# A change to a kernel

A Trainium2 kernel in raw Bass. Each change is traced through the code before it is run; then its result is given, and at the end why.

## The inputs

From the reference program:

~~~python
D_MODEL = 1024
BATCH = 1
SEQ = 512
DEPTH = 1
CHUNK = 64
HEAD_DIM = 64
N_HEADS_SB = 4
N_HEADS_CH = 8
CONV_CH = 256
CONV_WIDTH = 3
N_PREV_CHUNKS = 8
BAND = (N_PREV_CHUNKS + 1) * CHUNK
REL_CLIP = 128
Q_BLOCK = 128
D_SB = N_HEADS_SB * HEAD_DIM
D_CH = N_HEADS_CH * HEAD_DIM
D_MIX = D_SB + D_CH + CONV_CH
D_IN = 3 * D_SB + 3 * D_CH + 3 * CONV_CH
N_OUT_GROUPS = D_MIX // HEAD_DIM
D_FF = ((8 * D_MODEL // 3 + 255) // 256) * 256
EPS = 1e-6
CONV_CH_2 = D_MODEL
CONV_WIDTH_2 = 31
N_Q_HEADS = 16
N_KV_HEADS = 2
GROUP = N_Q_HEADS // N_KV_HEADS
ATTN_W = N_Q_HEADS * HEAD_DIM
KV_W = N_KV_HEADS * HEAD_DIM
WINDOW = 128
BLOCK = 128
ROPE_THETA = 10000.0
PEER_HEADS = 8
N_KEYS = 128
N_EXPERTS = N_KEYS * N_KEYS
PEER_DKEY = 256
PEER_DHALF = PEER_DKEY // 2
PEER_TOPK = 16
PEER_CHUNK = 128
IN_COLS = 2 * CONV_CH_2 + ATTN_W + 2 * KV_W + 2 * D_MODEL
NEG = -1e30
_drawn_inputs = setup_inputs
def setup_inputs(seed=0):
    out = dict(first_inputs(seed))
    for name, value in second_inputs(seed + 1).items():
        if name != "x":
            out[name + "_2"] = value
    return out
def setup_inputs(seed=0):
    import zlib
    import numpy as np
    out = dict(_drawn_inputs(seed))
    spreads = {}
    factors = {'q_norm_w': 4.404,
     'k_norm_w': 5.506,
     'out_norm_w': 3.567,
     'ffn_norm_w': 4.873,
     'norm1_g_2': 8.0,
     'b_in_2': 8.0,
     'conv_b_2': 64.0,
     'conv_ln_g_2': 64.0,
     'conv_ln_b_2': 64.0,
     'attn_sinks_2': 200.0,
     'norm2_g_2': 64.0,
     'final_g_2': 23.037}
    for name, (base, spread) in spreads.items():
        noise = np.random.default_rng([zlib.crc32(name.encode()), seed]).standard_normal(out[name].shape)
        drawn = base * np.exp(spread * noise) if base else spread * noise
        out[name] = __import__('jax').numpy.asarray(drawn.astype(out[name].dtype))
    for name, factor in factors.items():
        out[name] = (out[name] * factor).astype(out[name].dtype)
    return out
~~~

## The kernel

This version passes the check below. Parts that the changes do not touch are left out, as marked.

~~~python
from contextlib import ExitStack
import concourse.bass as bass
import numpy as np
from concourse import mybir
F32 = mybir.dt.float32
F32R = mybir.dt.float32r
BF16 = mybir.dt.bfloat16
F16 = mybir.dt.float16
I32 = mybir.dt.int32
U32 = mybir.dt.uint32
ALU = mybir.AluOpType
ACT = mybir.ActivationFunctionType
AX_X = mybir.AxisListType.X
P = 128
S = 512
# ... lines 16 to 127 left out
def build(nc, ins, out):
    with ExitStack() as ctx:
# ... lines 130 to 132 left out
        def sem(name):
            if name not in sems:
                sems[name] = ctx.enter_context(nc.semaphore(name))
            return sems[name]
# ... lines 137 to 155 left out
        z1 = esb("z1", [P, Z1_TILES, S], stack=one)
# ... lines 157 to 160 left out
        ab = esb("ab", [P, NT, S], stack=one)
        cvst0 = esb("cvst0", [P, NT, P], stack=one)
        cstat = esb("cstat", [P, 3, 8], stack=one)
        cvst = (cvst0, vst[:, 0, :, :])
        csc = (z1[:, 0:2, :], z1[:, 2:4, :], ab[:, 0:2, :])
# ... lines 166 to 383 left out
        def _(act):
# ... lines 385 to 466 left out
            def sb_logs(n):
                for a in range(NT + 2):
                    if a < NT:
# ... lines 470 to 473 left out
                        act.activation(ab[:, b, 0:w], ps[:, b, 0:w], ACT.Abs).then_inc(sem("sb_abs"), 1)
                    if 0 <= a - 1 < NT:
                        b, w, i = NT - a, a * P, 4 * n + a
                        act.wait_ge(sem("sb_abs"), i)
                        act.activation(ab[:, b, 0:w], ab[:, b, 0:w], ACT.Exp, scale=-1.0).then_inc(sem("sb_e"), 1)
                    if a >= 2:
                        b, w, i = NT + 1 - a, (a - 1) * P, 4 * n + a - 1
                        act.wait_ge(sem("sb_e"), i)
                        act.activation(ab[:, b, 0:w], ab[:, b, 0:w], ACT.Ln, bias=v("one")).then_inc(sem("sb_l"), 1)
            def sb_weights(n):
                for a in range(NT):
                    b, w, i = NT - 1 - a, (a + 1) * P, 4 * n + a + 1
                    act.wait_ge(sem("sb_cum"), i)
                    act.activation(ab[:, b, 0:w], ps[:, b, 0:w], ACT.Exp).then_inc(sem("sb_w0"), 1)
# ... lines 488 to 514 left out
            def weights(n):
                r, w = n % 3, (n % NT + 1) * P
                act.wait_ge(sem("ch_m"), n + 1)
                for e in range(2):
                    act.activation(csc[r][:, e, 0:w], csc[r][:, e, 0:w], ACT.Exp, bias=cstat[:, r, e:e + 1],
                                   accum_out=cstat[:, r, 2 + e:3 + e]).then_inc(sem("ch_e"), 1)
# ... lines 521 to 594 left out
            def exps(n):
# ... lines 596 to 599 left out
                for e in range(2):
                    act.activation(spr[:, n % 2, e, c:], ps[:, 3 + n % 2, 2 * P * e + c:2 * P * e + 2 * P], ACT.Exp,
                                   bias=st[:, 2 + e:3 + e], scale=SCALE, accum_out=st[:, 6 + e:7 + e]
# ... lines 603 to 801 left out
        def _(pe):
# ... lines 803 to 905 left out
            def sb_values(n):
# ... lines 907 to 913 left out
                for b in range(NT):
                    last = nc.tensor.matmul(ps[h, 4, b * P:S], vst[:, p, b, h], ab[:, b, 0:S - b * P],
# ... lines 916 to 942 left out
                    pe.wait_ge(sem("ch_s"), n)
# ... lines 944 to 948 left out
            def turn(n):
# ... lines 950 to 952 left out
                for e in range(2):
                    for b in range(n % NT + 1):
                        last = nc.tensor.transpose(ps[:, 2 + e, b * P:b * P + P], csc[n % 3][:, e, b * P:b * P + P], ident)
# ... lines 956 to 1271 left out
        def _(dve):
# ... lines 1273 to 1304 left out
            def weight_low(g):
                dve.wait_ge(sem("w_hi"), g + 1)
                dve.tensor_tensor(wl[:, g % 2, :], raw[:, g % 2, :], wh[:, g % 2, :].bitcast(F32), ALU.subtract
                                  ).then_inc(sem("w_lo"), 1)
# ... lines 1309 to 1314 left out
            for k in range(KD):
                x_low(0, k)
                if k == 0:
                    first_low(0)
                if k == 2:
                    first_low(1)
            weight_low(1)
            for k in range(KD):
                x_sum(0, k)
            weight_low(2)
            dve.wait_ge(sem("nm_rs"), 1)
            def z1_tile(t):
                tile_done(dve, "in1", t // 2, t % 2)
                z, bank = ORDER1[t], IN1_BANKS[t]
                if z in range(QA, QA + SB_PAIRS):
                    dve.scalar_tensor_tensor(z1[:, z, :], ps[:, bank, :], SCALE, rs, ALU.mult, ALU.mult
                                             ).then_inc(sem("ev_in1"), 1)
                else:
                    dve.tensor_tensor(z1[:, z, :], ps[:, bank, :], rs, ALU.mult).then_inc(sem("ev_in1"), 1)
            for t in range(4):
                z1_tile(t)
            weight_low(3)
            for t in (4, 5):
                z1_tile(t)
            def softplus(n):
                for a in range(NT + 1):
                    if a < NT:
                        b, w, i = NT - 1 - a, (a + 1) * P, NT * n + a + 1
                        dve.wait_ge(sem("sb_l"), i)
                        dve.scalar_tensor_tensor(spl[:, b, 0:w], ps[:, b, 0:w], 0.0, ab[:, b, 0:w], ALU.max, ALU.add
                                                 ).then_inc(sem("sb_sp0"), 1)
                    if a:
                        b, i = NT - a, NT * n + a
                        dve.wait_ge(sem("sb_sp0"), i)
                        dve.tensor_tensor(spl[:, b, 0:P], spl[:, b, 0:P], upper, ALU.mult).then_inc(sem("sb_sp"), 1)
            def masked(n):
                for a in range(NT):
                    b = NT - 1 - a
                    dve.wait_ge(sem("sb_w0"), NT * n + a + 1)
                    dve.scalar_tensor_tensor(ab[:, b, 0:P], ab[:, b, 0:P], 3.0e38, upper, ALU.min, ALU.mult
                                             ).then_inc(sem("sb_w"), 1)
            def head_normed(z):
                m = HEAD_NORMS[z]
                dve.wait_ge(sem("hn_rs"), m + 1)
                dve.scalar_tensor_tensor(z1[:, z, :], z1[:, z, :], v("qn" if z < KB else "kn"), hn[:, m % 2, :], ALU.mult,
                                         ALU.mult).then_inc(sem("hn_ap"), 1)
            def group_normed(j):
                m = GROUP_NORMS[j]
                dve.wait_ge(sem("hn_rs"), m + 1)
                dve.scalar_tensor_tensor(yT[:, j, :], yT[:, j, :], v("out_norm", j), hn[:, m % 2, :], ALU.mult,
                                         ALU.mult).then_inc(sem("hn_ap"), 1)
            softplus(0)
            z1_tile(6)
            masked(0)
            weight_low(4)
            softplus(1)
            z1_tile(7)
            masked(1)
            z1_tile(8)
            weight_low(5)
            softplus(2)
            head_normed(QB)
            z1_tile(9)
            masked(2)
            head_normed(KB)
            z1_tile(10)
            weight_low(6)
            softplus(3)
            z1_tile(11)
            masked(3)
            head_normed(QB + 1)
            z1_tile(12)
            weight_low(7)
            dve.wait_ge(sem("bt_ready"), 1)
            def shifted(n):
                p, i, r = n // NT, n % NT, n % 3
                w = (i + 1) * P
                dve.wait_ge(sem("ch_sc"), n + 1)
                if n >= 3:
                    dve.wait_ge(sem("ch_t"), n - 2)
# ... lines 1395 to 1400 stand in the diff
                dve.wait_ge(sem("ch_e"), 2 * n + 2)
                dve.reciprocal(cstat[:, r, 4:6], cstat[:, r, 2:4]).then_inc(sem("ch_r"), 1)
                dve.wait_ge(sem("ch_r"), n + 1)
                for e in range(2):
                    dve.tensor_scalar(csc[r][:, e, 0:w], csc[r][:, e, 0:w], cstat[:, r, 4 + e:5 + e], None, ALU.mult
                                      ).then_inc(sem("ch_p"), 1)
            def conv_part(c, a, b):
                y, hc = yT[:, SB_PAIRS + CH_PAIRS + c, :], z1[:, GC + c, :]
                for op in range(a, b):
                    if op == 0:
                        dve.wait_ge(sem("ev_in1"), done_in1(XC + c))
                        dve.tensor_tensor(hc, hc, z1[:, XC + c, :], ALU.mult).then_inc(sem("cv_1"), 1)
                    elif op == 1:
                        dve.wait_ge(sem("cv_1"), 4 * c + 1)
                        dve.tensor_scalar(y, hc, v("conv", 3 * c + 2), None, ALU.mult).then_inc(sem("cv_1"), 1)
                    elif op < 4:
                        back = op - 1
                        dve.wait_ge(sem("cv_1"), 4 * c + op)
                        dve.scalar_tensor_tensor(y[:, back:S], hc[:, 0:S - back], v("conv", 3 * c + 2 - back), y[:, back:S],
                                                 ALU.mult, ALU.add).then_inc(sem("cv_1"), 1)
                    else:
                        dve.wait_ge(sem("cv_1"), 4 * c + op)
                        dve.tensor_tensor(y, y, z1[:, GB + c, :], ALU.mult).then_inc(sem("cv_y"), 1)
            groups_split = 0
            def group_low(j):
                nonlocal groups_split
                groups_split += 1
                dve.wait_ge(sem("sp_h"), SPLIT["gr"] + groups_split)
                dve.tensor_tensor(gl[:, j, :], yT[:, j, :], gh[:, j, :].bitcast(F32), ALU.subtract).then_inc(sem("sp_l"), 1)
            g = 8
            for n in range(CH_BEATS):
                if 0 <= n - 1 < CH_STEPS:
                    shifted(n - 1)
                if 0 <= n - 2 < CH_STEPS:
                    divided(n - 2)
                if n == 0:
                    head_normed(KB + 1)
                if n - 2 in HEAD_BEAT:
                    head_normed(HEAD_BEAT[n - 2])
                if n - 2 in GROUP_BEAT:
                    group_normed(GROUP_BEAT[n - 2])
                if n:
                    for t in tiles_done_in(n - 1):
                        z1_tile(t)
                if n >= 2 and any(t % 2 for t in tiles_done_in(n - 2)):
                    weight_low(g)
                    g += 1
                if n in CONV_BEAT:
                    conv_part(*CONV_BEAT[n])
                if n in SPLIT_BEAT:
                    if n >= CH_STEPS:
                        dve.wait_ge(sem("cv_y"), 1)
# ... lines 1453 to 1462 stand in the diff
            group_low(7)
            add_to_x("out1", 1)
            dve.wait_ge(sem("nm_rs"), 2)
            with dve.Fori(0, FF_TILES // 2) as i:
                for q in range(2):
                    if q:
                        dve.wait_ge(sem("w_used"), i * 2 + (FIRST["ffn"] + 3))
                    else:
                        dve.wait_ge(sem("half_mm"), i * 2 + (HALVES["ffn"] + 1))
                    dve.wait_ge(sem("ffn_u"), i * 2 + (q + 1))
                    dve.tensor_tensor(sg[:, q, :], ps[:, q, :], rs, ALU.mult).then_inc(sem("ffn_g"), 1)
                for q in range(2):
                    if q:
                        dve.wait_ge(sem("w_used"), i * 2 + (FIRST["ffn"] + 4))
                    else:
                        dve.wait_ge(sem("half_mm"), i * 2 + (HALVES["ffn"] + 2))
                    dve.wait_ge(sem("hid_l"), i * 2 + (q + 1))
                    dve.tensor_tensor(hid[:, q, :], ps[:, 2 + q, :], rs, ALU.mult).then_inc(sem("ffn_um"), 1)
                for q in range(2):
                    dve.wait_ge(sem("ffn_s"), i * 2 + (q + 1))
                    dve.wait_ge(sem("ffn_um"), i * 2 + (q + 3))
                    dve.tensor_tensor(hid[:, q, :], hid[:, q, :], sg[:, q, :], ALU.mult).then_inc(sem("ffn_u"), 1)
            dve.wait_ge(sem("pos_loaded"), 16)
            two_pi = 2.0 * np.pi
            part1 = 6.28125
            part2 = float((np.array([two_pi - part1], np.float32).view(np.uint32) & np.uint32(0xFFFFF000))
                          .view(np.float32)[0])
            part3 = float(np.float32(two_pi - part1 - part2))
            to_whole = 1.5 * 2.0 ** 23
            limit = 3.1415925
            whole, angle = sqb[:, 0, :], sqb[:, 1, :]
            dve.wait_ge(sem("hid_l"), FF_TILES + 2)
            chain(dve.tensor_copy(angle, angles_in))
            chain(dve.tensor_scalar(angle, angle, v("inv"), None, ALU.mult))
            for q, shift in ((0, np.pi / 2), (1, 0.0)):
                a = angles[:, q, :]
                chain(dve.tensor_scalar(whole, angle, 1.0 / two_pi, shift / two_pi, ALU.mult, ALU.add))
                chain(dve.tensor_scalar(whole, whole, to_whole, None, ALU.add))
                chain(dve.tensor_scalar(whole, whole, -to_whole, None, ALU.add))
                chain(dve.scalar_tensor_tensor(a, whole, -part1, angle, ALU.mult, ALU.add))
                chain(dve.scalar_tensor_tensor(a, whole, -part2, a, ALU.mult, ALU.add))
                chain(dve.scalar_tensor_tensor(a, whole, -part3, a, ALU.mult, ALU.add))
                chain(dve.tensor_scalar(a, a, float(shift), limit, ALU.add, ALU.min))
                chain(dve.tensor_scalar(a, a, -limit, None, ALU.max))
            dve.sem_inc(sem("rp_a"), 1)
            for k in range(KD):
                if k < KD - 1:
                    dve.wait_ge(sem("down_sum"), k + 1)
                else:
                    dve.wait_ge(sem("w_used"), FIRST["in2"] + 2)
                dve.tensor_tensor(xT[:, k, :], xT[:, k, :], ps[:, k, :], ALU.add).then_inc(sem("x_tile"), 1)
                if k == 0:
                    dve.wait_ge(sem("w_lo"), FIRST["in2"] + 2)
                    weight_low(FIRST["in2"])
                else:
                    x_low(2, k - 1)
            x_low(2, KD - 1)
            weight_low(FIRST["in2"] + 1)
            for k in range(KD):
                x_sum(2, k)
            dve.tensor_scalar(nsink[:, :], v("sinks", 0, 2 * SWA_PAIRS), -1.0, None, ALU.mult).then_inc(sem("ns"), 1)
            conv_steps = TAPS + 1
            conv_done = 0
            def conv_step(n):
                i, m, q = n // (2 * conv_steps), n // 2 % conv_steps, n % 2
                j = 2 * i + q
                acc, u = u_tile(GATE + j), u_tile(VAL + j)
                if m == 0:
                    if q == 0:
                        dve.wait_ge(sem("ev_in2"), ORDER2.index(GATE + 2 * i + 1) + 1)
                    dve.tensor_tensor(u, u, acc, ALU.mult).then_inc(sem(f"cv2_{q}"), 1)
                    return
                back = m - 1
                w = v("conv2", j * TAPS + (TAPS - 1 - back))
                dve.wait_ge(sem(f"cv2_{q}"), i * TAPS + m)
                if back == 0:
                    dve.tensor_scalar(acc, u, w, v("conv2_b", j), ALU.mult, ALU.add).then_inc(sem(f"cv2_{q}"), 1)
                else:
                    dve.scalar_tensor_tensor(acc[:, back:S], u[:, 0:S - back], w, acc[:, back:S], ALU.mult, ALU.add
                                             ).then_inc(sem("cv2_y" if m == TAPS else f"cv2_{q}"), 1)
# ... lines 1543 to 1604 left out
            for t in range(4, Z2_TILES + 1):
# ... lines 1606 to 1612 left out
                if t % 2 == 0 and t < Z2_TILES:
                    weight_low(g0 + t // 2 + 1)
# ... lines 1615 to 1630 left out
            weight_low(g0 + 1)
# ... lines 1632 to 1635 left out
            weight_low(g0 + 2)
# ... lines 1637 to 1653 left out
            weight_low(g0 + 3)
# ... lines 1655 to 1662 left out
            weight_low(g0 + 4)
            for j in range(KD):
# ... lines 1665 to 1671 left out
                if j == 5:
                    weight_low(g0 + 5)
# ... lines 1674 to 1902 left out
~~~

## The check

Each version is built for the chip and then run in the instruction-level simulator with its race detector on. The run must end, and the outputs must be finite and agree with the reference within bounds. A version can fail by a data race, a semaphore race, a deadlock, NaN or inf, wrong values, a read of memory that it has not written, or a refusal by the build. The simulator fills memory that was never written with NaN and refuses most reads of bytes that still belong to an earlier tile.

## Change 1, to the kernel above

~~~diff
--- before.py
+++ after.py
@@ -1395,6 +1395,7 @@
                 dve.scalar_tensor_tensor(csc[r][:, :, 0:w], ps[:, 0:2, 0:w], SCALE, bt[:, 2 * p:2 * p + 2, (3 - i) * P:S],
                                          ALU.mult, ALU.add).then_inc(sem("ch_s"), 1)
                 dve.wait_ge(sem("ch_s"), n + 1)
+                dve.tensor_scalar(csc[r][:, 0, 0:w], csc[r][:, 0, 0:w], 1.0, None, ALU.mult, ALU.max, accum_out=cstat[:, r, 6:7])
                 dve.tensor_reduce(cstat[:, r, 0:2], csc[r][:, :, 0:w], AX_X, ALU.max, negate=True).then_inc(sem("ch_m"), 1)
             def divided(n):
                 r, w = n % 3, (n % NT + 1) * P
@@ -1453,10 +1454,10 @@
                     group_low(SPLIT_BEAT[n])
             assert g == FIRST["out1"] + 1
             group_normed(6)
+            weight_low(g)
             group_low(4)
+            group_normed(5)
             group_low(6)
-            weight_low(g)
-            group_normed(5)
             dve.wait_ge(sem("cv_y"), CV_TILES)
             group_low(5)
             group_normed(7)
~~~

### Trace

1. Hunk one adds in `shifted(n)` a `dve.tensor_scalar` that reads and writes `csc[r][:, 0, 0:w]` in place, multiplies by 1.0, has op1 `ALU.max`, and sends an accumulator output to `cstat[:, r, 6:7]`. It carries no increment. Hunk two reorders the DVE tail: from `group_normed(6)`, `group_low(4)`, `group_low(6)`, `weight_low(g)`, `group_normed(5)` to `group_normed(6)`, `weight_low(g)`, `group_low(4)`, `group_normed(5)`, `group_low(6)`. It writes `wl`, `yT[:,5]`, `gl[:,4]`, `gl[:,6]`, and touches semaphores `w_hi`, `w_lo`, `sp_h`, `sp_l`, `hn_rs`, `hn_ap`.

2. Operands of the new instruction. `cstat` is `[P, 3, 8]`, so column 6 exists. Columns 0:2 hold the negated max, 2:4 the sums, 4:6 the reciprocals; no printed line reads column 6. All operands are in SBUF and fp32. A multiply by 1.0 keeps finite values. The accumulator folds by max and its result is unused.

3. Ordering before the new instruction. For n = 0: `scalar_tensor_tensor` writes `csc[0][:, :, 0:128]` and increments `ch_s` to 1; `dve.wait_ge(sem("ch_s"), n + 1)` then waits for 1. The in-place read is therefore ordered after the write.

4. Ordering after it. The very next line is `dve.tensor_reduce(cstat[:, r, 0:2], csc[r][:, :, 0:w], ...)`. It reads `csc[r][:, 0, 0:w]`, which the new instruction has just written, on the same engine. Does anything order them? The new instruction has no `.then_inc`, and there is no wait between the two. The Trainium skill's VectorE page states that the DRAIN does not make a same-engine read-after-write safe, and that a copy of the tail of a just-written tile sees stale columns. The surrounding code follows that rule: `divided` puts `ch_r` between `reciprocal` and its reader, and `softplus` puts `sb_sp0` between its two writes.

5. Could the value being unchanged excuse it? Memory holds the same bits before and after a multiply by 1.0, so values would agree. A race detector works on accesses and their order, not on values. At n = 0, w = 128; at n = 3, w = 512; at the last step the same pair recurs. Every trip has the unordered write and read of `csc[r]` element 0.

6. Could the hold model order the two? All these operands start at partition 0, so by the page's held() a start-quadrant difference does not arise; the accumulator read also starts at partition 0. Nothing there holds `tensor_reduce`. The accumulator instruction is part of the same operation and supplies no semaphore.

7. Other engines. ACT `weights(n)` waits `ch_m >= n + 1`, incremented by `tensor_reduce`, then rewrites `csc[r][:, e, 0:w]` in place. The new write has no increment of its own; it stands earlier on the in-order DVE queue. The later completion of `tensor_reduce` may cover it, since the engine finishes in order. The direct RAW of step 4 does not depend on that.

8. Hunk two, `group_low`. It increments `groups_split` by program order: the calls remain 4, 6, then 5, 7, so the `sp_h` thresholds given to 4 and 6 are unchanged. `group_normed(5)` now precedes `group_low(6)`.

9. Is there a cycle? `weight_low(g)` waits `w_hi >= g + 1` and now precedes `group_low(4)`. If the ACT or other splitting engine made `w_hi` for this g only after something needing `sp_l` of group 4, a hang would follow. The lines that issue that split and the `raw` and `wh` reuse waits are left out. With g = `FIRST["out1"] + 1`, the half is the second weight of the out1 phase, and slot `g % 2` was last used by the final in1 weight, whose matmuls need no groups. That suggests no dependence, though the producer order is unseen.

10. `group_normed(5)` waits `hn_rs >= m + 1` and then increments `hn_ap`; moving it earlier than `group_low(6)` delays `sp_l` for group 6. Since `GROUP_NORMS` and the PE order are left out, no printed line shows `hn_rs` for group 5 needing `gl[:, 6]`. The relative order of the increments of `hn_ap` (6, 5, 7) and `sp_l` (4, 6, 5, 7) is unchanged. No fault is shown.

11. Weighing. The certain fault is the unordered DVE write and read of `csc[r][:, 0, 0:w]` in `shifted(0)`, met early, in the `CH_BEATS` loop, well before the tail of hunk two. A hang in the tail is only possible and would come later. Values stay the same, so wrong numbers are not the expected sign. The forecast is a data race reported by the detector at the first `shifted`.

Verdict before the run: it fails with a data race (chance of passing: 4 in 100).

### Result

The version failed with a data race.

~~~text
RaceCondition: Single-core race (core 0)
READ(z1) without proper synchronization with prior op WRITE(z1) which is DVE instruction #91, but this READ is only synchronized with DVE instructions through #90.
Prior Instruction I-8343 : DVE TensorScalarPtr wait:S[ch_s]>=1 out=[dt.float32@z1_set:[[12288, 128], [1, 128]], dt.float32@cstat_set+6:[[24, 128], [1, 1]]] in=[dt.float32@z1_set:[[12288, 128], [1, 128]], 1] op0=AluOpType.mult reverse0=False op1=AluOpType.max reverse1=False apply_transpose=False is_tensor_scalar_addr=False is_scalar_tensor_tensor=False is_tensor_tensor_scan=False negate_second_output=False 
Current Instruction I-8344 : DVE TensorReduce out=[dt.float32@cstat_set:[[24, 128], [1, 2]]] in=[dt.float32@z1_set:[[12288, 128], [512, 2], [1, 128]]] op=AluOpType.max axis=AxisListType.X negate=True  update:S[ch_m]++1
~~~

## Trying a fix

Step 4 found this fault: DVE instruction #91, the added `tensor_scalar` writing `z1` through `csc[0]`, carries no increment, and the `TensorReduce` reading it is synchronized only through #90. The repair tried here is to count the new write's completion and wait on it, leaving `ch_s` counts alone.

~~~diff
--- before.py
+++ after.py
@@ -1396,5 +1396,7 @@
                                          ALU.mult, ALU.add).then_inc(sem("ch_s"), 1)
                 dve.wait_ge(sem("ch_s"), n + 1)
-                dve.tensor_scalar(csc[r][:, 0, 0:w], csc[r][:, 0, 0:w], 1.0, None, ALU.mult, ALU.max, accum_out=cstat[:, r, 6:7])
+                dve.tensor_scalar(csc[r][:, 0, 0:w], csc[r][:, 0, 0:w], 1.0, None, ALU.mult, ALU.max, accum_out=cstat[:, r, 6:7]
+                                  ).then_inc(sem("ch_one"), 1)
+                dve.wait_ge(sem("ch_one"), n + 1)
                 dve.tensor_reduce(cstat[:, r, 0:2], csc[r][:, :, 0:w], AX_X, ALU.max, negate=True).then_inc(sem("ch_m"), 1)
             def divided(n):
~~~

One increment of `ch_one` per step makes the wait for `n + 1` exact, so `tensor_reduce` reads a finished write, and ACT behind `ch_m` is ordered too. The wait also orders the next write of the same `cstat` column. PE's `ch_s` thresholds keep their meaning. The risks are one more semaphore against the limit, and a deadlock in the reordered tail that the race hid; no printed line shows such a cycle, so a pass is likely. Chance of passing: 83 in 100.

The patched version passed the check.

The pass bears out the cause, and the patch cures the fault: `ch_one` supplies the completion that the reader lacked. The patched version was not run on a chip. The patch keeps the whole change and gives up only the chance for `tensor_reduce` to start before the new write has finished. No other printed line shows the same slip. The tail reorder passed together with the repaired hunk one and was not tested alone.

## Why change 1 failed

The deciding rule is that program order on the Vector engine does not make a read see the write just before it. The Trainium skill's VectorE page gives it: the DRAIN is no fence for a same-engine read-after-write. Before the change, the wait on `ch_s` stood between the last write of the buffer and `tensor_reduce`.

On a chip (not run), the hazard is real, but stale bytes equal the new ones if the main output is the multiply by 1.0. The code's operands suggest this, so harm to values is unlikely.

The trace in hindsight. The forecast was right. Step 4 decided it, and steps 3 and 5 hold with it. Step 7's "may cover it, since the engine finishes in order" was hedged, and the message does not test it; in the patched version the wait before `tensor_reduce` orders the new write ahead of `ch_m`, so nothing rests on it. Steps 9 and 10 rested on left-out lines. The patched version keeps the tail reorder of `weight_low(g)` and `group_normed(5)`, so that reorder causes no deadlock in the simulator; the doubts raised there are settled for the simulator only.

To carry over. When an instruction that rewrites a buffer in place is inserted between a semaphore wait and the buffer's reader on the Vector engine, check that a wait which covers the completion of the new write stands before the reader. The earlier wait covers only the earlier writer, even when the values do not change.
